# A change to a kernel

A Trainium2 kernel in raw Bass. Each change is traced through the code before it is run; then its result is given, and at the end why.

## The inputs

From the reference program:

~~~python
D_MODEL = 1024
BATCH = 1
SEQ = 1024
DEPTH = 1
D_FF = 2816
POOL_WIDTH = D_MODEL // 2
POOL_WINDOWS = (2, 4, 8, 16)
N_POOL_GROUPS = len(POOL_WINDOWS)
POOL_GROUP = POOL_WIDTH // N_POOL_GROUPS
N_SB_HEADS = 8
SB_HEAD_DIM = 64
SB_WIDTH = N_SB_HEADS * SB_HEAD_DIM
Q_BLOCK = 128
IN_WIDTH = POOL_WIDTH + 3 * SB_WIDTH + 2 * D_MODEL
RMS_EPS = 1e-6
kernel_name = "macaron_pool_stickbreaking_gated_hybrid"
_drawn_inputs = setup_inputs
def setup_inputs(seed: int = 0) -> dict:
    key = jax.random.key(seed)
    ks = jax.random.split(key, 20)
    f32 = jnp.float32
    def w(k, shape, fan_in):
        return jax.random.normal(k, shape, f32) * (fan_in ** -0.5)
    def gain(k, shape):
        return 1.0 + 0.05 * jax.random.normal(k, shape, f32)
    L = DEPTH
    return {
        "x": jax.random.normal(ks[0], (BATCH, SEQ, D_MODEL), f32),
        "ffn1_norm": gain(ks[1], (L, D_MODEL)),
        "ffn1_w_gate_up": w(ks[2], (L, D_MODEL, 2 * D_FF), D_MODEL),
        "ffn1_w_down": w(ks[3], (L, D_FF, D_MODEL), D_FF),
        "mix_norm": gain(ks[4], (L, D_MODEL)),
        "w_in": w(ks[5], (L, D_MODEL, IN_WIDTH), D_MODEL),
        "pool_w_group": w(ks[6], (L, N_POOL_GROUPS, POOL_GROUP, POOL_GROUP), POOL_GROUP),
        "pool_scale": gain(ks[7], (L, POOL_WIDTH)),
        "w_branch_pool": w(ks[8], (L, POOL_WIDTH, D_MODEL), POOL_WIDTH),
        "w_branch_attn": w(ks[9], (L, SB_WIDTH, D_MODEL), SB_WIDTH),
        "w_out": w(ks[10], (L, D_MODEL, D_MODEL), D_MODEL),
        "ffn2_norm": gain(ks[11], (L, D_MODEL)),
        "ffn2_w_gate_up": w(ks[12], (L, D_MODEL, 2 * D_FF), D_MODEL),
        "ffn2_w_down": w(ks[13], (L, D_FF, D_MODEL), D_FF),
        "final_norm": gain(ks[14], (D_MODEL,)),
    }
def setup_inputs(seed=0):
    import zlib
    import numpy as np
    out = dict(_drawn_inputs(seed))
    spreads = {}
    factors = {'pool_scale': 2.817, 'ffn2_norm': 3.247}
    for name, (base, spread) in spreads.items():
        noise = np.random.default_rng([zlib.crc32(name.encode()), seed]).standard_normal(out[name].shape)
        drawn = base * np.exp(spread * noise) if base else spread * noise
        out[name] = __import__('jax').numpy.asarray(drawn.astype(out[name].dtype))
    for name, factor in factors.items():
        out[name] = (out[name] * factor).astype(out[name].dtype)
    return out
~~~

## The kernel

This version passes the check below. Parts that the changes do not touch are left out, as marked.

~~~python
from contextlib import ExitStack
import concourse.bass as bass
from concourse import mybir
P = 128
SEQ, DM, DFF = 1024, 1024, 2816
PW, SBW, HD = 512, 512, 64
WINDOWS = (2, 4, 8, 16)
EPS = 1e-6
KT = DM // P
NT = SEQ // P
HALF = SEQ // 2
FT = DFF // P
# ... lines 13 to 16 left out
TA = NT // 2
# ... lines 18 to 33 left out
U_C = U_GATE + KT
# ... lines 35 to 54 left out
def attention_steps():
    steps = []
    for slot in range(2):
        for e in range(2):
            for qc in range(2):
                last_kb = (qc + 1) * HALF // P - 1
                for kb in range(last_kb, -1, -1):
                    q0 = max(qc * HALF, kb * P)
                    steps.append(dict(
                        slot=slot, e=e, qc=qc, kb=kb, q0=q0, c0=q0 - qc * HALF,
# ... lines 65 to 67 left out
NS = len(STEPS)
# ... lines 69 to 79 left out
def macaron_layer(nc, x, ffn1_norm, ffn1_w_gate_up, ffn1_w_down, mix_norm, w_in, pool_w_group, pool_scale,
# ... lines 81 to 86 left out
    with ctx:
# ... lines 88 to 98 left out
        def o_part(u, pair, th, rows=slice(0, P)):
# ... lines 100 to 112 left out
        mean_sq = at("mean_sq", [P, 4, NT], f32, o + 192)
        rstd = at("rstd", [P, 4, NT], f32, o + 320)
        pscale = at("pscale", [P, len(WINDOWS)], f32, o + 448)
        mean_eps = at("mean_eps", [P, 4, NT], f32, o + 480)
# ... lines 117 to 120 left out
        h = at("h", [P, NT, DM], f32, X0)
        o = X0 + NT * DM * FB
# ... lines 123 to 165 left out
        h_dram = nc.dram_tensor("h_dram", (NT, P, DM), f32, kind="Internal").ap()
# ... lines 167 to 171 left out
        x_in = [sem(f"x_in{t}") for t in range(NT)]
# ... lines 173 to 178 left out
        h_in = [sem(f"h_in{i}") for i in range(2)]
        gt_in = [sem(f"gt_in{i}") for i in range(2)]
        h_sp = sem("h_sp")
# ... lines 182 to 231 left out
        pv_ok = sem("pv_ok")
# ... lines 233 to 249 left out
        def _(sp_):
# ... lines 251 to 268 left out
            def load_gain(k):
                if k:
                    sp_.wait_ge(xn_ok, NT * k)
# ... lines 272 to 276 left out
            def mix_cols(g, ta, tb):
                unit(g, g % 2, in_cols[:, :, ta, :], in_cols[:, :, tb, :])
            for t in range(2):
                sp_.dma_start(h[:, t, :], x_rows[t]).then_inc(x_in[t], 16)
            load_gain(0)
            for t in range(2, NT):
                if t == TA:
                    gate_up(0, 0, 0, 0)
                sp_.dma_start(h[:, t, :], x_rows[t]).then_inc(x_in[t], 16)
            gate_up(0, 1, 1, 1)
            load_wd(0, wd_rows[0][:, 0])
            with sp_.Fori(0, PAIRS - 1) as i:
                gate_up(0, 2 * i + 2, 0, 2 * i + 2)
                gate_up(0, 2 * i + 3, 1, 2 * i + 3)
                load_wd(i + 1, wd_rows[0][:, i + 1])
            VC, QC, KC, GC = (PW + 2 * SBW) // P, PW // P, (PW + SBW) // P, (PW + 3 * SBW) // P
            mix_cols(U_P[0], 0, 1)
            mix_cols(U_V[0], VC, VC + 1)
            load_gain(1)
            mix_cols(U_P[1], 2, 3)
            for t in range(NT):
                sp_.wait_ge(d_free, AHEAD + 16 * NORM_D[1] + 2 * t + 2)
                sp_.dma_start(h_dram[t], h[:, t, :]).then_inc(h_sp, 16)
            sp_.wait_ge(xn_ok, 2 * NT)
            sp_.wait_ge(uhi, 2 * 2 * NT)
            for b in range(4):
                sp_.wait_ge(acc_free[b], Q_N2 + NQ)
            sp_.wait_ge(tr_free, 2 * 2 * (NT - TA))
            sp_.dma_start(wg_raw[:, :, :], pool_w_group.rearrange("o g c d -> c (o g) d")).then_inc(pool_in, 16)
            sp_.dma_start(pscale[:, :], pool_scale.rearrange("o (g c) -> c (o g)", c=P),
                          allow_slow_non_contiguous=True).then_inc(pool_in, 16)
            mix_cols(U_V[1], VC + 2, VC + 3)
            def pool_branch_unit(u):
                g = U_B + u
                sp_.wait_ge(whi, g - 1)
                sp_.wait_ge(wlo, g - 1)
                for ab in range(2):
                    t = 4 * u + 2 * ab
                    sp_.dma_start(w_raw[:, g % 2, ab].rearrange("p (k t) f -> p k t f", t=2),
                                  bp_cols[:, :, t:t + 2, :]).then_inc(raw_in[g % 2], 16)
            def spill_v():
                for b in range(4):
                    sp_.wait_ge(acc_free[b], Q_V[0] + 1)
                for s in range(2):
                    for part, t_ in ((0, v_hi), (1, v_lo)):
                        sp_.dma_start(kv_dram[part, s, :, 2 * SEQ:], t_[:, s, :].bitcast(f32)).then_inc(v_sp, 16)
            def spill_qk(m):
                for b in range(4):
                    sp_.wait_ge(acc_free[b], Q_QK + m + 1)
                for part, t_ in ((0, qk_hi), (1, qk_lo)):
                    sp_.dma_start(kv_dram[part, m, :, 0:2 * SEQ], t_[:, m, :].bitcast(f32)).then_inc(qk_sp[m], 16)
            def spill_pool_branch(m):
                for b in range(4):
                    sp_.wait_ge(acc_free[b], Q_B + m + 1)
                    sp_.dma_start(g_dram[2 * m + b % 2, b // 2, :, 2, :], pst[:, b, :]).then_inc(y_sp[b], 16)
            spill_v()
            pool_branch_unit(0)
            pool_branch_unit(1)
            mix_cols(U_QK, QC, KC)
            mix_cols(U_QK + 1, QC + 1, KC + 1)
            spill_pool_branch(0)
            spill_pool_branch(1)
            mix_cols(U_QK + 2, QC + 2, KC + 2)
            spill_pool_branch(2)
            spill_pool_branch(3)
            mix_cols(U_QK + 3, QC + 3, KC + 3)
            spill_qk(0)
            spill_qk(1)
            mix_cols(U_GATE, GC, GC + KT)
            mix_cols(U_GATE + 1, GC + 1, GC + KT + 1)
            mix_cols(U_GATE + 2, GC + 2, GC + KT + 2)
            def load_branch_unit(j):
                g = U_C + j
                sp_.wait_ge(whi, g - 1)
                sp_.wait_ge(wlo, g - 1)
                for k in range(0, BR, 2):
                    sp_.dma_start(w_raw[:, g % 2, 0, k:k + 2, :], ba_cols[:, k:k + 2, j, :]).then_inc(raw_in[g % 2], 16)
            def gate_place(th):
                return w_raw[:, th].rearrange("p a k f -> p (a k f)")[:, BR * P:]
            def load_gates(j, th):
# ... lines 357 to 362 stand in the diff
                for part, u in ((0, u_hi), (1, u_lo)):
                    for pair, ths, rows in ((0, 2, P), (2, 2, P), (3, 2, P), (1, 1, P)):
                        sp_.dma_start(u[:, 2 * pair:2 * pair + ths, 0:HALF].bitcast(f32),
                                      o_dram[part, pair, :, 0:ths * HALF].rearrange(
                                          "p (t n) -> p t n", t=ths)).then_inc(branch_in, 16)
                    sp_.dma_start(o_part(u, 1, 1, slice(0, P // 2)).bitcast(f32),
                                  o_dram[part, 1, 0:P // 2, HALF:]).then_inc(branch_in, 16)
            for it in range(2):
                for s in range(NS + 2):
                    if s % GUNIT == PIECES + 2 and s < NS:
                        j = 4 * it + s // GUNIT + 3
                        if j < KT:
                            mix_cols(U_GATE + j, GC + j, GC + KT + j)
                        elif j < KT + 2:
                            load_branch_unit(j - KT)
                    if s and s % FILL == 0:
                        fb = s // FILL - 1
                        j, b = 4 * it + fb // 4, fb % 4
                        sp_.wait_ge(acc_free[b], Q_GATE + j + 1)
                        sp_.dma_start(g_dram[j, b // 2, :, b % 2, :], gst[:, fb % 2, :]).then_inc(g_sp[fb % 2], 16)
                    if s >= 2 and STEPS[s - 2]["last"] and not (it == 1 and s == NS + 1):
                        x_ = STEPS[s - 2]
                        pair = 2 * (1 - it) + x_["slot"]
                        rows = slice(64 * x_["e"], 64 * x_["e"] + 64)
                        cols = slice(x_["qc"] * HALF, (x_["qc"] + 1) * HALF)
                        sp_.wait_ge(olo, AHEAD + GROUPS[NS] * it + GROUPS[s - 1])
                        for part, t_ in ((0, ost_hi), (1, ost_lo)):
                            sp_.dma_start(o_dram[part, pair, rows, cols], t_[rows, :].bitcast(f32)).then_inc(o_sp, 16)
                    if it == 0 and s >= 2 and (s - 1) % (NS // 2) == 0:
                        slot = (s - 1) // (NS // 2) - 1
                        if slot == 0:
                            sp_.wait_ge(v_sp, 64)
                        sp_.wait_ge(qk_sp[slot], 32)
                        sp_.wait_ge(pv_ok, (slot + 1) * NS // 2)
                        for part, qk_, v_ in ((0, qk_hi, v_hi), (1, qk_lo, v_lo)):
                            sp_.dma_start(qk_[:, slot, :].bitcast(f32),
# ... lines 399 to 404 stand in the diff
                        for b in range(4):
                            sp_.wait_ge(y_sp[b], 16 * KT // 2)
                        for b in range(2):
                            sp_.wait_ge(g_sp[b], AHEAD + GBANKS // 2 * 16)
                        for th in range(2):
                            load_gates(0, th)
                        load_outputs()
            load_branch_unit(2)
            for b in range(2):
                sp_.wait_ge(g_sp[b], AHEAD + 2 * GBANKS // 2 * 16)
            sp_.wait_ge(pv_ok, 2 * NS)
# ... lines 416 to 428 stand in the diff
                if j >= 2 and j + 2 < KT:
                    load_branch_unit(j + 2)
                for th in range(2):
                    load_gates(j + 1, th)
                if j % 2:
                    load_wd(D_C + (j + 1) // 2, wd_rows[1][:, (j + 1) // 2])
            for t in range(2):
                sp_.wait_ge(mix_ok, 2 * (KT - 1) + t + 1)
                gate_up(1, U_F2 + t, t, t)
            load_wd(D_F2, wd_rows[2][:, 0])
            with sp_.Fori(0, PAIRS - 1) as i:
                gate_up(1, U_F2 + 2 * i + 2, 0, 2 * i + 2)
                gate_up(1, U_F2 + 2 * i + 3, 1, 2 * i + 3)
                load_wd(D_F2 + i + 1, wd_rows[2][:, i + 1])
            load_gain(3)
            for t in range(NT):
                sp_.wait_ge(xn_ok, 3 * NT + t + 1)
                sp_.dma_start(out_rows[t], xn[:, t % 2, :]).then_inc(out_sp[t % 2], 16)
            for i in range(2):
                sp_.wait_ge(out_sp[i], NT // 2 * 16)
        @block.tensor
        def _(pe):
            def wait_bank(b, q):
                if not (isinstance(q, int) and q == 0):
                    pe.wait_ge(acc_free[b], q)
            def transposes(k, t):
                pe.wait_ge(xn_ok, NT * k + t + 1)
                if t == TA:
                    pe.wait_ge(d_free, AHEAD + 16 * (NORM_D[k] + 1 if k else 0))
                if t >= TA + 2:
                    pe.wait_ge(tr_free, 2 * (NT - TA) * k + 2 * (t - 2 - TA) + 2)
                for j in range(2):
                    b = 2 * (t % 2) + j + (4 if t >= TA else 0)
                    if t < TA:
                        wait_bank(b, NORM_Q[k] + t // 2)
                    for n in range(4):
                        last = nc.tensor.transpose(bank[:, b, n * P:(n + 1) * P],
                                                   xn[:, t % 2, (4 * j + n) * P:(4 * j + n + 1) * P], ident[:, :])
                    last.then_inc(acc_ready if t < TA else tr_ready, 1)
            def products(dst, w_slot, ab, rhs_hi, rhs_lo, part=(0, 3 * KT)):
                last = None
                for m in range(*part):
                    kt, p = m // 3, m % 3
                    lhs = (w_lo if p == 2 else w_hi)[:, w_slot, ab, kt, :]
                    last = nc.tensor.matmul(dst, lhs, (rhs_lo if p == 1 else rhs_hi)(kt),
                                            start=m == 0, stop=m == 3 * KT - 1)
                return last
            def unit_quad(g, par, q, fresh=None):
                pe.wait_ge(whi, g + 1)
                pe.wait_ge(wlo, g + 1)
                if fresh is not None:
                    for b in range(4):
                        wait_bank(b, q)
                for b in range(4):
                    th, ab = b // 2, b % 2
                    wait_bank(b, q)
                    cols = slice(th * HALF, (th + 1) * HALF)
                    parts = 1
                    if fresh is not None and th == 0:
                        parts = (NT - TA) // 2
                    elif fresh is not None and ab == 0:
                        pe.wait_ge(tr_free, 2 * (NT - TA) * (fresh + 1))
                    for part in range(parts):
                        n = 3 * KT // parts
                        last = products(bank[:, b, :], par, ab, lambda kt: u_hi[:, kt, cols],
                                        lambda kt: u_lo[:, kt, cols], part=(part * n, (part + 1) * n))
                        if parts > 1:
                            if part == parts - 1:
                                last.then_inc(acc_ready, 1)
                            transposes(fresh, TA + parts * b + part)
                    if parts == 1:
                        last.then_inc(acc_ready, 1)
            def down_tile(d, o, ft):
                t, dh = o // 2, o % 2
                if ft == 0:
                    pe.wait_ge(d_free, AHEAD + 16 * d + max(0, o - 3))
                toks, cols = slice(t * P, (t + 1) * P), slice(dh * HALF, (dh + 1) * HALF)
                for p in range(3):
                    last = nc.tensor.matmul(bank[:, 4 + o % 4, :], (act_lo if p == 1 else act_hi)[:, ft, toks],
                                            (wd_lo if p == 2 else wd_hi)[:, ft, cols], start=ft == 0 and p == 0,
# ... lines 509 to 523 left out
            def down_then_norm(d, k):
                for t in range(NT):
# ... lines 526 to 540 left out
            def v_quad(m):
# ... lines 542 to 544 left out
                for b in range(4):
                    wait_bank(b, q)
                    for t in (2 * b, 2 * b + 1):
                        toks = slice(t * P, (t + 1) * P)
# ... lines 549 to 554 left out
            def group_quad(m):
                pe.wait_ge(ylo, 2 * m + 2)
                pe.wait_ge(wglo, 1)
                for b in range(4):
                    th, ab = b // 2, b % 2
                    wait_bank(b, Q_G[m])
                    cols = slice(th * HALF, (th + 1) * HALF)
# ... lines 562 to 571 left out
            def pool_branch_quad(m):
# ... lines 573 to 578 left out
                for b in range(4):
                    wait_bank(b, Q_B + m)
                    cols = slice(b // 2 * HALF, (b // 2 + 1) * HALF)
# ... lines 582 to 591 left out
            def logits(s, i, x_):
                if s >= 3:
                    pe.wait_ge(a_ok, NS * i + s - 2)
                if s % (NS // 2) == 0:
                    pe.wait_ge(pair_in[x_["slot"]], AHEAD + 64 * i)
                rows = slice(64 * x_["e"], 64 * x_["e"] + 64)
                keys = slice(SEQ + x_["kb"] * P, SEQ + (x_["kb"] + 1) * P)
                qs = slice(x_["q0"], (x_["qc"] + 1) * HALF)
                dst = bank[:, 4 + s % 3, x_["c0"]:HALF]
                kh, kl = qk_hi[rows, x_["slot"], keys], qk_lo[rows, x_["slot"], keys]
                qh, ql = qk_hi[rows, x_["slot"], qs], qk_lo[rows, x_["slot"], qs]
                nc.tensor.matmul(dst, kh, qh, start=True, stop=False, skip_group_check=True)
                nc.tensor.matmul(dst, kh, ql, start=False, stop=False, skip_group_check=True)
                last = nc.tensor.matmul(dst, kl, qh, start=False, stop=not x_["diag"], skip_group_check=True)
                if x_["diag"]:
                    last = nc.tensor.matmul(bank[:, 4 + s % 3, x_["c0"]:x_["c0"] + P], ident_r[:, :], not_before[:, :],
                                            start=False, stop=True, skip_group_check=True)
                last.then_inc(z_ok, 1)
            def subtract_sums(s, i, x_):
                pe.wait_ge(splo, NS * i + s + 1)
                b, c0 = 4 + s % 3, x_["c0"]
                nc.tensor.matmul(bank[:, b, c0:HALF], neg_tri[:, :], sp_hi[:, s % 2, c0:HALF], start=False,
                                 stop=False, skip_group_check=True)
                last = nc.tensor.matmul(bank[:, b, c0:HALF], neg_tri[:, :], sp_lo[:, s % 2, c0:HALF], start=False,
                                        stop=x_["first"], skip_group_check=True)
                if not x_["first"]:
                    pe.wait_ge(clo, PASSED[NS] * i + PASSED[s])
                    c1 = c0 + P if x_["diag"] else c0
                    nc.tensor.matmul(bank[:, b, c1:HALF], neg_ones[:, :], carry_hi[:, c1:HALF], start=False,
                                     stop=False, skip_group_check=True)
                    last = nc.tensor.matmul(bank[:, b, c1:HALF], neg_ones[:, :], carry_lo[:, c1:HALF], start=False,
                                            stop=True, skip_group_check=True)
                last.then_inc(t_ok, 1)
            def weigh(s, i, x_):
                pe.wait_ge(alo, NS * i + s + 1)
                if x_["first"]:
                    pe.wait_ge(olo, AHEAD + GROUPS[NS] * i + GROUPS[s])
                dst = bank[:, 7, x_["c0"]:HALF]
                keys = slice(x_["kb"] * P, (x_["kb"] + 1) * P)
                vh, vl = v_hi[:, x_["slot"], keys], v_lo[:, x_["slot"], keys]
                ah, al = a_hi[:, s % 2, x_["c0"]:HALF], a_lo[:, s % 2, x_["c0"]:HALF]
                nc.tensor.matmul(dst, vh, ah, start=x_["first"], stop=False, skip_group_check=True)
                nc.tensor.matmul(dst, vh, al, start=False, stop=False, skip_group_check=True)
                nc.tensor.matmul(dst, vl, ah, start=False, stop=x_["last"], skip_group_check=True).then_inc(pv_ok, 1)
            def gate_part(s, i):
                fb, part = s // FILL, s % FILL
                j, b = fb // 4, fb % 4
                th, ab = b // 2, b % 2
                if part == 0:
                    if b == 0:
                        pe.wait_ge(whi, U_GATE + 4 * i + j + 1)
                        pe.wait_ge(wlo, U_GATE + 4 * i + j + 1)
                    wait_bank(b, Q_GATE + 4 * i + j)
                cols = slice(th * HALF, (th + 1) * HALF)
                n = 3 * KT // FILL
                last = products(bank[:, b, :], j % 2, ab, lambda kt: u_hi[:, kt, cols],
                                lambda kt: u_lo[:, kt, cols], part=(part * n, (part + 1) * n))
                if part == FILL - 1:
                    last.then_inc(acc_ready, 1)
            pe.wait_ge(mix_set, 4)
            for b in range(4):
                wait_bank(b, Q_GATE)
            with pe.Fori(0, 2) as i:
                logits(0, i, STEPS[0])
                logits(1, i, STEPS[1])
                for s in range(NS + 1):
                    if s < NS:
                        gate_part(s, i)
                    if s + 2 < NS:
                        logits(s + 2, i, STEPS[s + 2])
                    if s < NS:
                        subtract_sums(s, i, STEPS[s])
                    if s:
                        weigh(s - 1, i, STEPS[s - 1])
            def branch_tile(j, par, i):
                pe.wait_ge(whi, U_C + j + 1)
                pe.wait_ge(wlo, U_C + j + 1)
                for th in range(2):
                    b = 2 * par + th
                    wait_bank(b, Q_C + i)
                    if th == 1 and isinstance(j, int) and j == 0:
                        pe.wait_ge(o_last, 2)
# ... lines 674 to 683 stand in the diff
                branch_tile(2 * i + 1, 1, i)
            down_then_norm(D_C + KT // 2 - 1, 2)
            swiglu(U_F2, Q_F2, D_F2, 2)
            down(D_F2 + PAIRS - 1, range(16))
        @block.scalar
        def _(act):
            def split_hi(g, par, q_free):
                act.wait_ge(raw_in[par], 32 * (g // 2 + 1) if isinstance(g, int) else g_raw(g))
                if q_free is not None:
                    act.wait_ge(acc_ready, 4 * (q_free + 1))
                nc.scalar.activation(w_hi[:, par], w_raw[:, par], ACT.Copy).then_inc(whi, 1)
            def g_raw(pair_count):
                return pair_count
            def split_loop(units_before, par, q_free):
                act.wait_ge(raw_in[par], 32 * (units_before + 1))
                act.wait_ge(acc_ready, 4 * (q_free + 1))
                nc.scalar.activation(w_hi[:, par], w_raw[:, par], ACT.Copy).then_inc(whi, 1)
            def split_static(g):
                split_loop_or_first = None if g < 2 else quad_of(g - 2)
                split_hi(g, g % 2, split_loop_or_first)
            def split_branch(par, units_before, done):
                act.wait_ge(raw_in[par], 32 * (units_before + 1))
                act.wait_ge(acc_ready, 4 * Q_C + done)
                nc.scalar.activation(w_hi[:, par, 0, 0:BR], w_raw[:, par, 0, 0:BR], ACT.Copy).then_inc(whi, 1)
            def split_down(d):
                act.wait_ge(wd_in, 16 * (d + 1))
                if not (isinstance(d, int) and d == 0):
                    act.wait_ge(d_ready, AHEAD + 16 * d)
                nc.scalar.activation(wd_hi[:, :, :], wd_raw[:, :, :], ACT.Copy).then_inc(wdhi, 1)
            def wait_transposed(k, t, j):
                if t < TA:
                    act.wait_ge(acc_ready, 4 * NORM_Q[k] + 2 * t + j + 1)
                else:
                    act.wait_ge(tr_ready, 2 * (NT - TA) * k + 2 * (t - TA) + j + 1)
            def square(k, t):
                if k == 0:
                    act.wait_ge(x_in[t], 16)
                else:
                    act.wait_ge(d_free, AHEAD + 16 * NORM_D[k] + 2 * t + 2)
                if t >= 2 and k < 3:
                    wait_transposed(k, t - 2, 1)
                if t >= 2 and k == 3:
                    act.wait_ge(out_sp[t % 2], 16 * (t // 2))
                nc.scalar.activation(xn[:, t % 2, :], h[:, t, :], ACT.Square, scale=float(DM) ** -0.5,
                                     accum_out=mean_sq[:, k, t:t + 1]).then_inc(ms_ok, 1)
            def take_hi(k, t):
                for j in range(2):
                    b = 2 * (t % 2) + j + (4 if t >= TA else 0)
                    wait_transposed(k, t, j)
                    nc.scalar.activation(u_hi[:, 4 * j:4 * j + 4, t * P:(t + 1) * P],
                                         bank[:, b, :].rearrange("p (n c) -> p n c", n=4), ACT.Copy).then_inc(uhi, 1)
            def norm(k):
                taken = 0
                for t in range(NT + 2):
                    if k == 0 and t == TA:
                        for early in range(taken, TA):
                            take_hi(k, early)
                        taken = TA
                        split_static(0)
                    if t < NT:
                        square(k, t)
                    if k < 3 and t - 2 >= taken:
                        take_hi(k, t - 2)
                        taken = t - 1
                    if k == 2 and t == TA + 1:
                        split_static(U_F2)
            def silu(n, q):
                for th in range(2):
                    act.wait_ge(acc_ready, 4 * q + 2 * th + 1)
                    act.wait_ge(acc_free[2 * th + 1], q)
                    nc.scalar.activation(sg[:, th, :], bank[:, 2 * th, :], ACT.Silu).then_inc(acc_free[2 * th], 1)
            def split_tile(n, slot, d, q=None, mixed=None):
                if q is not None:
                    act.wait_ge(acc_free[1], q + 1)
                    act.wait_ge(acc_free[3], q + 1)
                else:
                    act.wait_ge(mix_ok, mixed)
                if not (isinstance(d, int) and d == 0):
                    act.wait_ge(d_ready, AHEAD + 16 * d)
                nc.scalar.activation(act_hi[:, slot, :], prod[:, :], ACT.Copy).then_inc(ahi_t, 1)
            def swiglu(g0, q0, d0, n0, end):
                half = g0 // 2
# ... lines 766 to 768 left out
                split_loop(half + 1, 0, q0)
                silu(n0 + 1, q0 + 1)
                def pair(i, more):
                    split_tile(n0 + 2 * i - 1, 1, d0 + i - 1, q=q0 + 2 * i - 1)
                    split_loop(half + i, 1, q0 + 2 * i - 1)
# ... lines 774 to 776 left out
                    if more:
                        split_loop(half + i + 1, 0, q0 + 2 * i)
# ... lines 779 to 792 left out
            def take_v(m):
                for b in range(4):
                    if b == 0:
                        if m == 0:
                            act.wait_ge(h_sp, NT * 16)
# ... lines 798 to 879 left out
            def weights(s, i, x_):
                act.wait_ge(t_ok, NS * i + s + 1)
                if s >= 2:
                    act.wait_ge(pv_ok, NS * i + s - 1)
# ... lines 884 to 886 left out
            def split_piece(j, piece, i):
# ... lines 888 to 891 left out
                ab, kts = 2 * piece // PIECES, slice(KT // 2 * (piece % 2), KT // 2 * (piece % 2 + 1))
# ... lines 893 to 922 left out
            act.wait_ge(pv_ok, 2 * NS)
# ... lines 924 to 927 left out
            half = U_C // 2
            split_branch(1, half, 0)
            sigmoids(0)
            split_branch(0, half + 1, 2)
# ... lines 932 to 934 left out
            def branch_pair(i, more):
                split_tile(A_C + 2 * i - 1, 1, D_C + i - 1, mixed=4 * i)
                split_branch(1, half + i, 4 * i)
                sigmoids(2 * i)
                if more:
                    split_branch(0, half + i + 1, 4 * i + 2)
# ... lines 941 to 952 left out
        def _(dve):
# ... lines 954 to 973 left out
            def scale_rows(k, t):
                n = NT * k + t
# ... lines 976 to 980 left out
            def take_lo(k, t):
                for j in range(2):
                    b = 2 * (t % 2) + j + (4 if t >= TA else 0)
                    dve.wait_ge(uhi, 2 * NT * k + 2 * t + j + 1)
                    cols = slice(t * P, (t + 1) * P)
# ... lines 986 to 995 left out
            def norm(k, factor=None):
                taken = 0
                for t in range(NT + 3):
                    if t < NT and k:
# ... lines 1000 to 1006 left out
                    if 1 <= t <= NT:
# ... lines 1008 to 1020 left out
            def split_tile(n, slot):
                dve.wait_ge(ahi_t, n + 1)
                nc.vector.tensor_tensor(act_lo[:, slot, :], prod[:, :], act_hi[:, slot, :].bitcast(f32),
# ... lines 1024 to 1066 left out
            def take_v(m):
                for b in range(4):
                    hi_taken()
                    for s in range(2):
                        cols = slice(2 * b * P, (2 * b + 2) * P)
# ... lines 1072 to 1085 left out
            def take_group(m):
                for b in range(4):
                    hi_taken()
                    g, th = 2 * m + b % 2, b // 2
                    cols = slice(th * HALF, (th + 1) * HALF)
# ... lines 1091 to 1151 left out
            def split_sp(s, i, x_):
# ... lines 1153 to 1155 left out
                cols = slice(x_["c0"], HALF)
# ... lines 1157 to 1159 left out
                nc.vector.tensor_tensor(lo, src, hi.bitcast(f32), ALU.subtract).then_inc(splo, 1)
            def split_carry(s, i, x_):
                dve.wait_ge(carry_ok, CARRIES[NS] * i + CARRIES[s + 1])
                dve.wait_ge(t_ok, NS * i + s + 1)
                src, hi, lo = carry[:, x_["c0"]:], carry_hi[:, x_["c0"]:], carry_lo[:, x_["c0"]:]
                nc.vector.tensor_copy(hi, src).then_inc(chi, 1)
                dve.wait_ge(chi, PASSED[NS] * i + PASSED[s + 1])
                nc.vector.tensor_tensor(lo, src, hi.bitcast(f32), ALU.subtract).then_inc(clo, 1)
            def split_a(s, i, x_):
                dve.wait_ge(a_ok, NS * i + s + 1)
                if s >= 2:
                    dve.wait_ge(pv_ok, NS * i + s - 1)
                src, hi, lo = (t_[:, s % 2, x_["c0"]:HALF] for t_ in (a, a_hi, a_lo))
                nc.vector.tensor_tensor(lo, src, hi.bitcast(f32), ALU.subtract).then_inc(alo, 1)
            def take_o(s, i, x_):
                n = GROUPS[s + 1]
                rows = slice(64 * x_["e"], 64 * x_["e"] + 64)
                dve.wait_ge(pv_ok, NS * i + s + 1)
                dve.wait_ge(o_sp, AHEAD + 32 * (GROUPS[NS] * i + n - 1))
                nc.vector.tensor_copy(ost_hi[rows, :], bank[rows, 7, :]).then_inc(ohi, 1)
                dve.wait_ge(ohi, GROUPS[NS] * i + n)
                nc.vector.tensor_tensor(ost_lo[rows, :], bank[rows, 7, :], ost_hi[rows, :].bitcast(f32),
                                        ALU.subtract).then_inc(olo, 1)
            def split_piece(j, piece, i):
                par = (j + 1) % 2
                if piece < PIECES - 1:
                    dve.wait_ge(wpiece, (PIECES - 1) * (4 * i + j) + piece + 1)
                else:
                    dve.wait_ge(whi, U_GATE + 4 * i + j + 2)
                ab, kts = 2 * piece // PIECES, slice(KT // 2 * (piece % 2), KT // 2 * (piece % 2 + 1))
                last = nc.vector.tensor_tensor(flat(w_lo[:, par, ab, kts, :]), flat(w_raw[:, par, ab, kts, :]),
                                               flat(w_hi[:, par, ab, kts, :]).bitcast(f32), ALU.subtract)
                if piece == PIECES - 1:
                    last.then_inc(wlo, 1)
            with dve.Fori(0, 2) as i:
                for s in range(2):
                    softplus(s, i, STEPS[s])
                    split_sp(s, i, STEPS[s])
                for s in range(NS + 1):
                    if 2 <= s % GUNIT <= PIECES + 1:
                        split_piece(s // GUNIT, s % GUNIT - 2, i)
                    if s < NS:
                        if not STEPS[s]["last"]:
                            split_carry(s, i, STEPS[s])
                        split_a(s, i, STEPS[s])
                    if s >= 1 and STEPS[s - 1]["last"]:
                        take_o(s - 1, i, STEPS[s - 1])
                    if s + 2 < NS:
                        softplus(s + 2, i, STEPS[s + 2])
                        split_sp(s + 2, i, STEPS[s + 2])
            dve.wait_ge(olo, AHEAD + 2 * GROUPS[NS])
            dve.wait_ge(acc_ready, 4 * (Q_C - 1) + 2)
            head = slice(P // 2, P)
            for u, part in ((u_hi, ost_hi), (u_lo, ost_lo)):
                nc.vector.tensor_copy(o_part(u, 1, 1, head), part[head, :].bitcast(f32)).then_inc(o_last, 1)
            def gate_pool(i, par, th):
                gates, j = sg2 if th else sg, 2 * i + par
                dve.wait_ge(sig_ok, 2 * j + th + 1)
                pool_out = w_raw[:, th].rearrange("p a k f -> p (a k f)")[:, BR * P + 2 * HALF:]
                nc.vector.tensor_tensor(gates[:, 0, :], gates[:, 0, :], pool_out, ALU.mult).then_inc(gated, 1)
            def gate_attention(i, par, th):
                gates, j = sg2 if th else sg, 2 * i + par
                b = 2 * par + th
                dve.wait_ge(acc_ready, 4 * Q_C + 2 * j + th + 1)
                nc.vector.tensor_tensor(gates[:, 1, :], gates[:, 1, :], bank[:, b, :], ALU.mult).then_inc(acc_free[b], 1)
                dve.wait_ge(gated, 2 * j + th + 1)
                dve.wait_ge(acc_free[b], Q_C + i + 1)
                if not (isinstance(j, int) and j == 0):
                    dve.wait_ge(alo_t, A_C + j)
                nc.vector.tensor_tensor(prod[:, th * HALF:(th + 1) * HALF], gates[:, 0, :], gates[:, 1, :],
                                        ALU.add).then_inc(mix_ok, 1)
            split_branch(1, U_C + 2)
            for th in range(2):
                gate_pool(0, 0, th)
            for th in range(2):
                gate_attention(0, 0, th)
            split_branch(0, U_C + 3)
            split_tile(A_C, 0)
            split_down(D_C)
            for th in range(2):
# ... lines 1240 to 1246 stand in the diff
                for o in range(16):
                    if o in (4, 8):
                        gate_pool(i, 0, o // 4 - 1)
# ... lines 1250 to 1257 stand in the diff
                split_tile(A_C + 2 * i, 0)
                gate_attention(i, 1, 0)
                split_down(D_C + i)
                gate_attention(i, 1, 1)
            with dve.Fori(1, KT // 2 - 1) as i:
                branch_pair(i, True)
            branch_pair(KT // 2 - 1, False)
            split_tile(A_C + KT - 1, 1)
            norm(2, 1.0)
            split_static(U_F2 + 1)
            swiglu(U_F2, Q_F2, D_F2, A_F2, end=True)
            norm(3, 0.5)
        @block.gpsimd
        def _(pool):
            def norm_rows(k):
                for t in range(NT):
                    n = NT * k + t
                    pool.wait_ge(ms_ok, n + 1)
                    nc.gpsimd.tensor_scalar(mean_eps[:, k, t:t + 1], mean_sq[:, k, t:t + 1], EPS, None,
                                            ALU.add).then_inc(eps_ok, 1)
                    pool.wait_ge(eps_ok, n + 1)
                    if n == 0:
                        pool.wait_ge(half_set, 1)
                    nc.gpsimd.tensor_tensor(rstd[:, k, t:t + 1], mean_eps[:, k, t:t + 1], minus_half[:, :],
                                            ALU.pow).then_inc(rstd_ok, 1)
            for ahead in (d_free, d_ready, olo, o_sp, *pair_in, *g_sp):
                pool.sem_inc(ahead, AHEAD)
            nc.gpsimd.iota(pos_i[:, :], pattern=[[1, PAD]], base=1, channel_multiplier=0).then_inc(pos_set, 1)
            nc.gpsimd.memset(minus_half[:, :], -0.5).then_inc(half_set, 1)
            nc.gpsimd.memset(zeros_f[:, :], 0.0).then_inc(const_set, 1)
            nc.gpsimd.memset(ones_f[:, :], -1.0).then_inc(const_set, 1)
            pool.wait_ge(const_set, 2)
            nc.gpsimd.affine_select(out=ident[:, :], in_=zeros_f[:, :], compare_op=ALU.not_equal, fill=1.0, base=0,
                                    pattern=[[-1, P]], channel_multiplier=1).then_inc(const_set, 1)
            nc.gpsimd.affine_select(out=tri_f[:, :], in_=ones_f[:, :], compare_op=ALU.is_ge, fill=0.0, base=0,
                                    pattern=[[-1, P]], channel_multiplier=1).then_inc(const_set, 1)
            nc.gpsimd.affine_select(out=mask_f[:, :], in_=zeros_f[:, :], compare_op=ALU.is_gt, fill=MASKED, base=0,
                                    pattern=[[1, P]], channel_multiplier=-1).then_inc(const_set, 1)
            norm_rows(0)
            norm_rows(1)
            pool.wait_ge(h_sp, NT * 16)
            pool.wait_ge(d_ready, AHEAD + 16 * (NORM_D[1] + 1))
            nc.gpsimd.memset(xpad[:, :, 0:PAD], 0.0).then_inc(const_set, 1)
            for b in range(4):
                pool.wait_ge(y_sp[b], 16 * KT // 2)
            def carry_on(s, i, x_):
                pool.wait_ge(sp_ok, NS * i + s + 1)
                if i or PASSED[s]:
                    pool.wait_ge(clo, PASSED[NS] * i + PASSED[s])
                c0 = x_["c0"]
                c1 = c0
                if x_["diag"]:
                    nc.gpsimd.tensor_copy(carry[:, c0:c0 + P], sp[:, s % 3, c0:c0 + P]).then_inc(carry_ok, 1)
                    c1 = c0 + P
                if not x_["first"]:
                    pool.wait_ge(carry_ok, CARRIES[NS] * i + CARRIES[s])
                    nc.gpsimd.tensor_tensor(carry[:, c1:HALF], carry[:, c1:HALF], sp[:, s % 3, c1:HALF],
                                            ALU.add).then_inc(carry_ok, 1)
            for i in range(2):
                for s in range(NS):
                    if not STEPS[s]["last"]:
                        carry_on(s, i, STEPS[s])
            norm_rows(2)
            norm_rows(3)
_INS = ["x", "ffn1_norm", "ffn1_w_gate_up", "ffn1_w_down", "mix_norm", "w_in", "pool_w_group", "pool_scale",
        "w_branch_pool", "w_branch_attn", "w_out", "ffn2_norm", "ffn2_w_gate_up", "ffn2_w_down", "final_norm"]
_OUTS = [((1, SEQ, DM), "float32")]
def kernel(**inputs):
    import numpy as _np
    import concourse.bacc as _bacc
    from concourse import mybir as _mybir
    from concourse.bass_utils import run_bass_kernel_spmd as _run
    nc = _bacc.Bacc("TRN2", target_bir_lowering=False, num_devices=1)
    arrays, args = {}, []
    for name in _INS:
        arr = _np.ascontiguousarray(inputs[name])
        arrays[f"in_{name}_dram"] = arr
        args.append(nc.dram_tensor(f"in_{name}_dram", arr.shape, _mybir.dt.from_np(arr.dtype), kind="ExternalInput").ap())
    for i, (shape, dtype) in enumerate(_OUTS):
        dt = _mybir.dt.from_np(_np.dtype(dtype))
# ... lines 1338 to 1341 left out
~~~

## The check

Each version is built for the chip and then run in the instruction-level simulator with its race detector on. The run must end, and the outputs must be finite and agree with the reference within bounds. A version can fail by a data race, a semaphore race, a deadlock, NaN or inf, wrong values, a read of memory that it has not written, or a refusal by the build. The simulator fills memory that was never written with NaN and refuses most reads of bytes that still belong to an earlier tile.

## Change 1, to the kernel above

~~~diff
--- before.py
+++ after.py
@@ -357,6 +357,11 @@
                 if j:
                     sp_.wait_ge(mix_ok, 2 * (j - 1) + th + 1)
                 sp_.dma_start(gate_place(th), g_dram[j, th].rearrange("p a n -> p (a n)")).then_inc(gt_in[th], 16)
+            H_TILES = [(slice(0, 1), slice(2, 3), slice(4, 6)), (slice(1, 2), slice(3, 4), slice(6, 8))]
+            def load_h(slot):
+                sp_.wait_ge(pv_ok, NS + (slot + 1) * NS // 2)
+                for ts in H_TILES[slot]:
+                    sp_.dma_start(h[:, ts, :], h_dram[ts].rearrange("t p n -> p t n")).then_inc(h_in[slot], 16)
             def load_outputs():
                 sp_.wait_ge(acc_ready, 4 * (Q_C - 1) + 2)
                 sp_.wait_ge(o_sp, AHEAD + 32 * (2 * GROUPS[NS] - 1))
@@ -399,6 +404,8 @@
                                           kv_dram[part, slot, :, 0:2 * SEQ]).then_inc(pair_in[slot], 16)
                             sp_.dma_start(v_[:, slot, :].bitcast(f32),
                                           kv_dram[part, slot, :, 2 * SEQ:]).then_inc(pair_in[slot], 16)
+                    if it == 1 and s == NS // 2 + 2:
+                        load_h(0)
                     if it == 1 and s == 3 * GUNIT + PIECES + 3:
                         sp_.wait_ge(whi, U_C + 1)
                         sp_.wait_ge(wlo, U_C + 1)
@@ -416,13 +423,6 @@
             sp_.wait_ge(olo, AHEAD + 2 * GROUPS[NS])
             load_wd(D_C, wd_rows[1][:, 0])
             load_branch_unit(3)
-            sp_.wait_ge(h_sp, NT * 16)
-            def load_h(half):
-                ts = slice(half * NT // 2, (half + 1) * NT // 2)
-                sp_.dma_start(h[:, ts, :], h_dram[ts].rearrange("t p n -> p t n")).then_inc(h_in[half], 16)
-            for th in range(2):
-                load_gates(1, th)
-            load_h(0)
             load_h(1)
             load_gain(2)
             for j in range(1, KT - 1):
@@ -674,10 +674,10 @@
                     branch_sum(b, lambda w, kt: w[:, par, 0, kt, :],
                                lambda kt: o_part(u_hi, kt, th), lambda kt: o_part(u_lo, kt, th))
             pe.wait_ge(branch_in, 2 * 5 * 16)
+            branch_tile(0, 0, 0)
+            branch_tile(1, 1, 0)
             pe.wait_ge(a_ok, 2 * NS)
             pe.wait_ge(olo, AHEAD + 2 * GROUPS[NS])
-            branch_tile(0, 0, 0)
-            branch_tile(1, 1, 0)
             with pe.Fori(1, KT // 2) as i:
                 branch_tile(2 * i, 0, i)
                 down(D_C + i - 1, range(16))
@@ -1240,7 +1240,8 @@
                 gate_pool(0, 1, th)
             for th in range(2):
                 gate_attention(0, 1, th)
-            dve.wait_ge(h_in[0], 16)
+            for half in h_in:
+                dve.wait_ge(half, 3 * 16)
             def branch_pair(i, more):
                 split_tile(A_C + 2 * i - 1, 1)
                 split_branch(1, U_C + 2 * i + 2)
@@ -1250,8 +1251,6 @@
                         gate_attention(i, 0, o // 4 - 1)
                     if o in (12, 14):
                         gate_pool(i, 1, o // 2 - 6)
-                    if o == NT:
-                        dve.wait_ge(h_in[1], 16)
                     if o == 9 and more:
                         split_branch(0, U_C + 2 * i + 3)
                     add_down(D_C + i - 1, o, 1.0)
~~~

### Trace

1. The diff, hunk by hunk.
- Hunk 1 (SP): new `load_h(slot)`. It waits on `pv_ok`, then issues three DMAs `h_dram` → `h` on `h_in[slot]`.
- Hunk 2 (SP): `load_h(0)` is called inside the attention loop at `it == 1`, `s == NS // 2 + 2`.
- Hunk 3 (SP): removes `wait_ge(h_sp, NT * 16)`, the old `load_h`, the two `load_gates(1, th)` calls and `load_h(0)`. `load_h(1)` stays.
- Hunk 4 (PE): `branch_tile(0, 0, 0)` and `branch_tile(1, 1, 0)` move ahead of the waits on `a_ok` and `olo`. Banks 0 to 3.
- Hunks 5 and 6 (DVE): one wait of 48 on each `h_in` replaces two waits of 16.

2. NS. With `HALF // P` = 4, `qc = 0` gives `kb` 3..0, 4 steps, and `qc = 1` gives 7..0, 8 steps. That is 12 per `e`, 24 per slot, NS = 48. `weigh` adds 1 to `pv_ok` per step, 96 in all, which matches `wait_ge(pv_ok, 2 * NS)`.

3. Counts on `h_in`. Slot 0 loads tiles 0, 2, 4, 5 and slot 1 loads tiles 1, 3, 6, 7, so all eight are covered once. Three DMAs of 16 give 48 on each semaphore. The Trainium skill, "DMA: Bandwidth & Descriptors", states that only the full count means that all data has landed. 48 is the full count, and no later increment exists. The shapes `[P, n, DM]` agree on both sides.

4. Can `load_h(0)` hang? It waits for `pv_ok >= 48 + 24 = 72` at SP step `it = 1`, `s = 26`. Increment 72 comes from `weigh(23, 1)`, which PE issues at its step 24. SP issued the output spill for step 23 (`s = 25`) beforehand, along with all earlier spills and loads. The first loop pass uses the same kind of wait, `(slot + 1) * NS // 2`, at `s = 25`. PE up to its step 24 depends only on SP work issued before `s = 26`, so the wait is met. `load_h(1)` waits for 96, which the earlier `sp_.wait_ge(pv_ok, 2 * NS)` has already met.

5. Does the read of `h_dram` lose its order now that the `h_sp` wait is gone? ACT runs `act.wait_ge(h_sp, NT * 16)` in `take_v(0)`. That comes before ACT's attention work. `pv_ok` follows `alo`, `alo` follows `a_ok`, and `a_ok` comes from ACT's `weights`. So `pv_ok >= 72` implies `h_sp == 128`, and the chain orders the read.

6. Does the early write into `h` overwrite live attention buffers? The wait on `h_sp` before `take_v` shows that the region at `X0` is reused. The layout of `qk_hi`, `qk_lo`, `v_hi` and `v_lo` is in lines left out. Slot 0's last reader is `weigh(23, 1)`, and `pv_ok >= 72` covers it. Whether tiles 0, 2, 4, 5 are exactly slot 0's bytes cannot be decided from the printed lines.

7. PE move. Each `branch_tile` keeps `whi`, `wlo`, `wait_bank(b, Q_C + i)` and `o_last`, and `branch_in` still precedes it. It writes banks `2 * par + th`, that is 0 to 3. The waits on `a_ok` and `olo` guard banks 4 to 7, which `down_tile` writes as `4 + o % 4`. Both waits still come before the first `down`. `o_last` itself follows `dve.wait_ge(olo, AHEAD + 2 * GROUPS[NS])`, and `wait_bank` still guards banks 0 to 3, so the move adds no unguarded bank access.

8. The removed `load_gates(1, th)`. Is it reissued elsewhere? The printed calls are `load_gates(0, th)` inside the attention loop and `load_gates(j + 1, th)` for `j` in `range(1, KT - 1)`, which gives j + 1 = 2..7. The lines between `load_wd(D_C, ...)` and the loop header appear in full in hunk 3, and none of them loads gates. Lines 357 to 362, 399 to 404 and 416 to 428 hold no other call. The old count was 1 + 1 + 6 = 8 loads per `th`, so `gt_in[th]` ended at 128. The new count is 7, so it ends at 112, and tile 1's gates are never loaded.

9. What SP does next. The second load is now `load_gates(2, 0)`, which waits for `mix_ok >= 2 * (2 - 1) + 0 + 1 = 3`. `gate_attention` adds 1 to `mix_ok` per call. Tile 0 gives 1 and 2, and tile 1 with `th = 0` gives 3. So SP stands until tile 1 has been mixed.

10. What tile 1 needs. `gate_attention(0, 1, 0)` follows `gate_pool(0, 1, 0)` on DVE, which waits for `sig_ok >= 2 * 1 + 0 + 1 = 3`. `gate_pool` also reads `pool_out`, which lies inside `gate_place(th)`, written by the DMA on `gt_in[th]`. SP never waits on `gt_in`, and the printed `gate_pool` has no wait on it. The only printed order from that DMA to the read is therefore through `sig_ok`. The body of `sigmoids` is left out. For the passing code to be free of a race, the producer of `sig_ok` for tile 1 must wait for the second load, `gt_in[th] >= 32`. The diff does not touch the ACT block.

11. Running it by hand.
- After `load_gates(0, th)`, `gt_in[th]` is 16. `sigmoids(0)` passes, `sig_ok` reaches 2 and `mix_ok` reaches 2.
- ACT then needs `gt_in[0] >= 32` for tile 1.
- The next increment of `gt_in[0]` sits behind `mix_ok >= 3` on SP.
- `mix_ok` = 3 sits behind `sig_ok >= 3` on DVE.
- `sig_ok` = 3 sits behind `gt_in[0] >= 32` on ACT.

The three engines form a cycle, and no schedule breaks it. SP does pass `load_h(1)` and `load_gain(2)` first, but neither one increments `gt_in`.

12. Is anything met earlier? `dve.wait_ge(half, 3 * 16)` comes after `gate_attention(0, 1, th)` and is never reached. `branch_tile(1, 1, 0)` needs branch unit 1, loaded in the attention loop at `j = KT + 1`, and it runs before the hang. The early DMA of step 6 runs before the hang too. It would fail first only if the tile lists did not match the layout that is left out.

13. Weighing. The cycle in step 11 is certain on every schedule. It rests on the printed counts and on the `gt_in` wait that step 10 derives for the passing code. A race from `load_h(0)` into attention buffers would come earlier, but no printed line shows it. Its guard, `pv_ok >= 72`, matches slot 0's last use. The forecast is a deadlock at branch tile 1, with SP on `mix_ok >= 3`, DVE on `sig_ok >= 3` and ACT on `gt_in[0]`.

Verdict before the run: it deadlocks (chance of passing: 2 in 100).

### Result

The version deadlocked.

~~~text
DeadlockException: Deadlock detected!
simulate(): machine quiescent with 44 timeline(s) still parked — deadlock:
  core 0 I-4227: parked on SemWait { wait: SyncWait { sync_type: semaphore, id: 162, ant_name: Some("alo_t"), wait_mode: sem_ge_reg, wait_value: None, wait_reg: Some("PE_tmp_4224") }, receive_overhead_ns: 29 }
  core 0 I-504: parked on SemWait { wait: SyncWait { sync_type: semaphore, id: 160, ant_name: Some("mix_ok"), wait_mode: sem_ge_imm, wait_value: Some(3), wait_reg: None }, receive_overhead_ns: 0 }
  core 0 I-6595: parked on SemWait { wait: SyncWait { sync_type: semaphore, id: 118, ant_name: Some("gt_in0"), wait_mode: sem_ge_imm, wait_value: Some(32), wait_reg: None }, receive_overhead_ns: 4 }
  core 0 I-8518: parked on SemWait { wait: SyncWait { sync_type: semaphore, id: 158, ant_name: Some("sig_ok"), wait_mode: sem_ge_imm, wait_value: Some(3), wait_reg: None }, receive_overhead_ns: 7 }
~~~

## Trying a fix

Steps 8 to 11 found this cycle: SP is parked on `mix_ok` 3, `gt_in0` stands short of 32, and `sig_ok` short of 3. The `alo_t` wait on PE follows from it. Restoring both `load_gates(1, th)` before `load_h(1)` supplies the missing load and keeps the old order.

~~~diff
--- before.py
+++ after.py
@@ -424,4 +424,6 @@
             load_wd(D_C, wd_rows[1][:, 0])
             load_branch_unit(3)
+            for th in range(2):
+                load_gates(1, th)
             load_h(1)
             load_gain(2)
~~~

The restored calls wait for `mix_ok` 1 and 2, which tile 0 supplies without any `h_in`, and raise each `gt_in` to 32. Final counts return to 128. `load_h(1)` again follows tile 0's mixing. The remaining risk is a fault behind the hang: the `H_TILES` split against the left-out layout, or the wait of 48. The early load and the moved branch tiles already ran without a report, so a pass is likely. Chance of passing: 88 in 100.

The patched version passed the check.

The run confirms that the cycle is gone and that no second fault stood behind it in the simulator; the patched version was not run on a chip. The patch cures the fault. It gives up one overlap: `load_h(1)` now stands behind `mix_ok` 1 and 2, as before the change. By the printed counts the two calls could also stand between `load_h(1)` and `load_gain(2)`, which no run tested; whether that order is free of a race rests on the layout that is left out.

## Why change 1 failed

The deciding rule is in the code: gate load `j` waits for tile `j - 1` to be mixed, and that mixing needs tile `j - 1`'s own load (the wait on `gt_in0` in the message), so each tile's load must be issued before the load of the next one. Before the change, the calls for tile 1 stood between `load_branch_unit(3)` and the loop. A chip would hang too: the Trainium skill, "Debugging Trainium Hangs", names unsatisfiable semaphore waits as a cause (not run).

The trace in hindsight. The forecast was right: step 8 found the missing load, and steps 9 to 11 built the cycle that the message shows. One clause of step 7 is false: not each `branch_tile` waits on `o_last`, only tile 0 at `th == 1`, and tile 1 follows that wait by PE's program order. This has no part in the hang.

Step 10 rested on the left-out body of `sigmoids`, and the wait of 32 that it inferred is in the message. Step 5's chain through ACT's `weights` also leaned on left-out lines. Step 6 left the layout under `load_h(0)` open. The patched version keeps that early load, the removal of the `h_sp` wait and the PE move, and the check reported no race there.

To carry over. When a removed block holds calls unrelated to the rewrite, list each one and recount the increments on its semaphore against the remaining calls. Then check what the next surviving call waits on: a chained load such as `load_gates(j, th)` may wait for work that needs the deleted one.
